# Two-layer modulated transformer: GLU feed-forward, sparse attention, S5 and pooling mixers

A Trainium2 kernel in Tile, and a series of changes to it. Each change is traced through the code, then its result is given.

The kernel is written as Python generators that `Sched` runs at build time against a cost model; the order in which they issue instructions is the program order, since `manual_schedule` is on. `loader` brings weight blocks through two raw slots, and `splitter` turns each into a high and a low F32R part, which `mm3` (or `proj_t`) multiplies in three matmuls into a PSUM bank. `startup` builds the first modulation and normalised input, after which each layer runs a feed-forward, a mixer and a second feed-forward. `Ev` objects and `Slots` decide when a generator may issue; Tile then orders each access behind the earlier accesses to the same tile that it conflicts with, adding semaphores where they are needed. Tiles are named by tag, and with `bufs=1` a tag's next tile gets its slot only after the earlier one is released.

## The inputs

The reference program's inputs, by name, type and shape:

~~~text
x: float32 [1, 512, 1024]
c: float32 [1, 1024]
ada_w: float32 [2, 1024, 9216]
ada_b: float32 [2, 9216]
norm_ffn1: float32 [2, 1024]
ffn1_w_in: float32 [2, 1024, 5632]
ffn1_w_out: float32 [2, 2816, 1024]
norm_mix: float32 [2, 1024]
w_in: float32 [2, 1024, 1816]
w_out: float32 [2, 1024, 1024]
out_norm: float32 [2, 1024]
pool_w: float32 [2, 4, 64, 64]
pool_b: float32 [2, 4, 64]
pool_scale: float32 [2, 256]
q_norm: float32 [2, 64]
k_norm: float32 [2, 3, 64]
cmp_pe: float32 [2, 2, 32, 64]
cmp_k_w1: float32 [2, 2048, 128]
cmp_k_w2: float32 [2, 128, 64]
cmp_v_w1: float32 [2, 2048, 128]
cmp_v_w2: float32 [2, 128, 64]
s5_lam_re: float32 [2, 16, 64]
s5_lam_im: float32 [2, 16, 64]
s5_log_dt: float32 [2, 16]
s5_b_re: float32 [2, 16, 64, 16]
s5_b_im: float32 [2, 16, 64, 16]
s5_c_re: float32 [2, 16, 16, 64]
s5_c_im: float32 [2, 16, 16, 64]
s5_d: float32 [2, 16, 16]
glu_w: float32 [2, 256, 256]
glu_b: float32 [2, 256]
norm_ffn2: float32 [2, 1024]
ffn2_w_in: float32 [2, 1024, 5632]
ffn2_w_out: float32 [2, 2816, 1024]
~~~

## The kernel

This version passes the check below. Parts that the changes do not touch are left out, as marked.

~~~python
import heapq
import math
from contextlib import ExitStack
import numpy as np
import concourse.bass as bass
import concourse.tile as tile
from concourse import mybir
from concourse._compat import with_exitstack
import concourse._compat as _compat
def _warn_once_fixed(msg, *args, **kwargs):
    kwargs.pop("level", None)
    pass
_compat.warn_once_per_call_stack = _warn_once_fixed
_compat.log.warn_once_per_call_stack = _warn_once_fixed
try:
    import concourse.bass as _b
    _b.log.warn_once_per_call_stack = _warn_once_fixed
except Exception:
    pass
F32 = mybir.dt.float32
F32R = mybir.dt.float32r
BF16 = mybir.dt.bfloat16
AF = mybir.ActivationFunctionType
OP = mybir.AluOpType
AX = mybir.AxisListType
S, D, DEPTH = 512, 1024, 2
DFF = 2816
NF = DFF // 128
N_IN = 1816
EPS = 1e-6
NEG = -1e30
PE_SH = 2
ARR = 700.0
CHUNKS = (6, 6, 6, 4)
HALVES = ((0, 256), (256, 512))
E_F32 = float(np.float32(math.e))
E_LN_ERR = 1.0 - math.log(float(np.float32(math.e)))
SP = {}
_o = 0
for _n, _w in (("n1", 8), ("nm", 8), ("n2", 8), ("adab", 72), ("ogp", 2), ("ogn", 4), ("ogs", 2),
               ("pb", 2), ("psc", 2), ("glub", 2), ("s5d", 8), ("lre", 8), ("lim", 8), ("ldt", 8),
               ("qg", 64), ("kg", 128), ("kcg", 64)):
    SP[_n] = (_o, _o + _w)
    _o += _w
NSP = _o
MP = {}
_o = 0
for _n, _w in (("poolw", 256), ("gluw", 512), ("w2", 128), ("pe", 64)):
    MP[_n] = (_o, _o + _w)
    _o += _w
NMP = _o
CS = {}
# ... lines 53 to 57 left out
NCS = _o
C_POOL, C_Q, C_KV, C_GATE, C_S5 = 0, 256, 768, 1536, 1560
def stream_plan():
    plan = []
    for l in range(DEPTH):
        for w in (1, 2):
            if w == 2:
# ... lines 65 to 71 left out
                for grp in ((0, 1, 6, 7), (2, 3, 4, 5)):
                    for dg in range(2):
                        for i in range(2):
                            plan.append(("wo", l, (grp[2 * i], dg)))
            f0 = 0
            for n in CHUNKS:
# ... lines 78 to 86 left out
def unit_cols(u):
    return 280 * (u[2][2] - u[2][1]) if u[0] == "q" and u[2][0] == 1 else 1024
# ... lines 89 to 95 left out
    def rows(m, n):
        return m.reshape(n, 128, m.shape[1]).transpose(1, 0, 2)
# ... lines 98 to 126 left out
def cols8(v):
    return v.reshape(-1, 128).T
def pack_w1(inp):
    w = np.stack([inp["cmp_k_w1"], inp["cmp_v_w1"]], 1)
    return np.ascontiguousarray(w.reshape(DEPTH, 2, 16, 128, 128).transpose(0, 1, 3, 2, 4).reshape(DEPTH, 2, 128, 2048))
def pack_small(inp):
# ... lines 133 to 135 left out
    for l in range(DEPTH):
        def put(name, v):
            a, b = SP[name]
            sp[l, :, a:b] = v
# ... lines 140 to 151 left out
        put("s5d", np.tile(d, (1, 4)).T)
# ... lines 153 to 179 left out
    def put(name, v):
        a, b = CS[name]
        c[:, a:b] = v
# ... lines 183 to 196 left out
    def tables(pos):
        ang = pos.astype(np.float32)[:, None] * inv[None, :]
        cs, sn = np.cos(ang).astype(np.float32), np.sin(ang).astype(np.float32)
        return np.concatenate([cs, cs], 1), np.concatenate([-sn, sn], 1)
# ... lines 201 to 210 left out
SLACK = 1200.0
NSLACK = 500.0
LAT = {"pe": 150.0, "act": 100.0, "dve": 100.0, "pool": 120.0}
class Ev:
    def __init__(self):
        self.t = None
        self.w = []
class Sched:
    def __init__(self):
        self.now = 0.0
        self.heap = []
        self.seq = 0
        self.free = {}
    def push(self, t, g):
        self.seq += 1
        heapq.heappush(self.heap, (max(t, self.now), self.seq, g))
    def spawn(self, g):
        self.push(self.now, g)
    def set(self, ev, t=None):
        ev.t = self.now if t is None else max(t, self.now)
        for g in ev.w:
            self.push(ev.t, g)
        ev.w = []
# ... lines 234 to 248 left out
    def use(self, eng, cost):
        end = max(self.now, self.free.get(eng, 0.0)) + cost
        self.free[eng] = end
        return end + LAT[eng]
class Slots:
    def __init__(self, sch, names, fifo=False):
        self.s = sch
        self.free = [(0.0, n) for n in names]
        self.wait = []
        self.fifo = fifo
    def take(self, n=1, keep=0):
        ev = None
        while len(self.free) < n + keep or (self.fifo and self.wait and self.wait[0] is not ev):
            if ev is None or not self.fifo:
                ev = Ev()
                self.wait.append(ev)
            else:
                ev.t = None
            yield ev
        if self.fifo and ev is not None:
            self.wait.remove(ev)
        self.free.sort(key=lambda e: e[0])
        got, self.free = self.free[:n], self.free[n:]
        if self.fifo and self.wait:
            self.s.set(self.wait[0])
        if got[-1][0] > self.s.now:
            yield got[-1][0]
        return [g[1] for g in got]
    def get(self, keep=0):
        r = yield from self.take(1, keep)
        return r[0]
    def put(self, n, t):
        self.free.append((t, n))
        if self.fifo:
            if self.wait:
                self.s.set(self.wait[0])
        else:
            w, self.wait = self.wait, []
            for ev in w:
                self.s.set(ev)
@with_exitstack
def kernel_body(ctx, tc, xT, c, ada, ws, sp, mp, bc, w1, c_cols, ada_pe, cst, out):
    nc = tc.nc
    ctx.enter_context(tc.manual_schedule())
    sb = ctx.enter_context(tc.tile_pool(name="sb", bufs=1))
    ps = ctx.enter_context(tc.tile_pool(name="ps", bufs=1, space=bass.MemoryType.PSUM))
    K = Sched()
    cnt = [0]
    def sbt(shape, dt, tag):
        cnt[0] += 1
        return sb.tile(shape, dt, name=f"s{cnt[0]}", tag=tag)
    def width(ap):
        n = 1
        for d in ap.shape[1:]:
            n *= d
        return n
    table = ["", {AF.Copy, AF.Identity, AF.Square}]
    TABLES = {AF.Silu: {AF.Silu, AF.Sin, AF.Tanh}, AF.Gelu_apprx_tanh: {AF.Gelu_apprx_tanh, AF.Tanh},
              AF.Exp: {AF.Exp, AF.Tanh}, AF.Tanh: {AF.Tanh}, AF.Sin: {AF.Sin}}
    base = {AF.Copy, AF.Identity, AF.Square}
    def inps(*aps):
        return 68 if any(isinstance(a, bass.AP) and a.space == bass.MemoryType.PSUM for a in aps) else 0
    def act(o, i, func=AF.Copy, **kw):
        nc.scalar.activation(o, i, func, **kw)
        cost = (51 if inps(i) else 93) + 0.833 * width(i) + (93 if "accum_out" in kw else 0)
        if func not in base and func not in table[1]:
            table[1] = base | TABLES[func]
            cost += 1283
        return K.use("act", cost)
    def tt(o, a, b, op):
        nc.vector.tensor_tensor(o, a, b, op)
        return K.use("dve", 65 + inps(a, b) + 1.045 * width(o))
    def stt(o, a, s, b, op0, op1, **kw):
        nc.vector.scalar_tensor_tensor(o, a, s, b, op0=op0, op1=op1, **kw)
        return K.use("dve", 65 + inps(a, b) + 1.045 * width(o))
    def ts(o, a, s1, s2, op0, op1=None):
        if op1 is None:
            nc.vector.tensor_scalar(o, a, s1, None, op0=op0)
        else:
            nc.vector.tensor_scalar(o, a, s1, s2, op0=op0, op1=op1)
        return K.use("dve", 65 + inps(a) + (1.045 if inps(a) or width(o) >= 64 else 0.6) * width(o))
    def vcopy(o, a):
        nc.vector.tensor_copy(o, a)
        return K.use("dve", 65 + inps(a) + (1.045 if inps(a) else 0.55) * width(o))
    def red(o, i, op, axis=AX.X):
        nc.vector.tensor_reduce(o, i, axis=axis, op=op)
        return K.use("dve", 65 + inps(i) + 1.045 * width(i))
    def recip(o, i):
        nc.vector.reciprocal(o, i)
        return K.use("dve", 70 + 6.4 * width(o))
    def ptt(o, a, b, op):
        nc.gpsimd.tensor_tensor(o, a, b, op)
        if op == OP.pow:
            return K.use("pool", 300 + 165.0 * width(o))
        return K.use("pool", 150 + 2.1 * width(o))
    def pts(o, a, s1, s2=None, op0=OP.mult, op1=OP.mult):
        if s2 is None:
            nc.gpsimd.tensor_scalar(o, a, s1, None, op0=op0)
        else:
            nc.gpsimd.tensor_scalar(o, a, s1, s2, op0=op0, op1=op1)
        return K.use("pool", (245 if isinstance(s1, bass.AP) else 140) + 0.9 * width(o))
    def mm(o, l, r, start=True, stop=True):
        nc.tensor.matmul(o, l, r, start=start, stop=stop)
        n = width(r)
        if l.dtype == F32R:
            return K.use("pe", max(107.0, 0.4217 * n))
        return K.use("pe", max(214.0, 1.67 * n))
    def mm3(o, wh, wl, ah, al, start, stop):
        mm(o, wh, ah, start, False)
        mm(o, wh, al, False, False)
        return mm(o, wl, ah, False, stop)
    def calm(t):
        return t + SLACK
    def tr(o, i, idn):
        nc.tensor.transpose(o, i, idn)
        return K.use("pe", 107.0)
    def f(ap):
        return ap.bitcast(F32)
# ... lines 367 to 369 left out
    def pbank(n):
        cnt[0] += 1
        return n, ps.tile([128, 512], F32, name=f"p{cnt[0]}", tag=n)
    def bank(keep=2):
        n = yield from banks.get(keep)
        return pbank(n)
    def wbank():
        n = yield from banks.get()
        return pbank(n)
    def wbank2():
        ns = yield from banks.take(2)
        return [pbank(n) for n in ns]
    def tmp(dt=F32):
        n = yield from tmps.get()
        return n, sbt([128, 512], dt, n)
    def tmpn(*dts):
        ns = yield from tmps.take(len(dts))
        return [(n, sbt([128, 512], dt, n)) for n, dt in zip(ns, dts)]
    def small():
        n = yield from smalls.get()
        return n, sbt([128, 16], F32, n)
# ... lines 391 to 397 left out
    def C(name):
        a, b = CS[name]
        return cs[:, a:b]
    def P_(l, name):
        a, b = SP[name]
        return spt[l][:, a:b]
# ... lines 404 to 406 left out
    for u in plan:
        offs.append(offs[-1] + 128 * unit_cols(u))
    raws = Slots(K, ["r0", "r1"])
    his = Slots(K, [f"wh{i}" for i in range(4)])
    los = Slots(K, [f"wl{i}" for i in range(4)])
    units = [dict(ev=Ev()) for _ in plan]
    dmax = [Ev() for _ in plan]
    wgate = {0: Ev(), 2: Ev(), 4: Ev()}
    def wsrc(i):
        n = unit_cols(plan[i])
        return bass.AP(tensor=ws.tensor, offset=ws.offset + offs[i], ap=[[n, 128], [1, n]])
    def dma(o, i, nbytes):
        nc.sync.dma_start(o, i)
        end = max(K.now + 2000.0, K.free.get("dma", 0.0)) + nbytes / 340.0
        K.free["dma"] = end
        return end
    def loader():
        for i, u in enumerate(plan):
            n = unit_cols(u)
            if i in wgate:
                yield wgate[i]
            rn = yield from raws.get()
            r = sbt([128, 1024], F32, rn)
            units[i].update(rn=rn, raw=r[:, :n])
            K.set(dmax[i], dma(r[:, :n], wsrc(i), n * 512))
            yield K.now
    def splitter():
        for i, u in enumerate(plan):
            yield dmax[i]
            d = units[i]
            n = unit_cols(u)
            hn = yield from his.get()
            hi = sbt([128, 1024], F32R, hn)[:, :n]
            t = act(hi, d["raw"])
            ln = yield from los.get()
            lo = sbt([128, 1024], F32R, ln)[:, :n]
            yield t
            t = (ptt if i in (2, 3) else tt)(lo, d["raw"], f(hi), OP.subtract)
            raws.put(d["rn"], t)
            d.update(hn=hn, ln=ln, hi=hi, lo=lo)
            K.set(d["ev"], t)
    upos = [0]
    def take(kind):
        i = upos[0]
        upos[0] += 1
        assert plan[i][0] == kind, (plan[i], kind)
        return units[i]
    def done(u, t):
        his.put(u["hn"], t)
        los.put(u["ln"], t)
    silu_c = {}
    def load_c(Kreg):
        cb = Kreg[:, 0:1024]
        yield dma(cb, bass.AP(tensor=c.tensor, offset=c.offset, ap=[[0, 128], [1, D]]), 128 * 4096)
        yield act(cb, cb, AF.Silu)
        silu_c["c"] = cb
    def ada_task(l, ms, slots, scr, pace, after):
        evs = {}
        todo = [(m, j) for m in ms for j in range(8)]
        depth = 4
        def issue(i):
            m, j = todo[i]
            r = m * 8 + j
            t = dma(slots[:, i % depth, :],
                    bass.AP(tensor=ada.tensor, offset=ada.offset + (l * 72 + r) * 128 * D, ap=[[D, 128], [1, D]]),
                    128 * 4096)
            evs[i] = t
        for i in range(min(depth - 1, len(todo))):
            issue(i)
        for i, (m, j) in enumerate(todo):
            if i + depth - 1 < len(todo):
                issue(i + depth - 1)
            yield evs[i]
            while K.free.get("dve", 0) > K.now and pace:
                yield K.free["dve"] + 50
            t = stt(scr, slots[:, i % depth, :], 1.0, silu_c["c"], OP.mult, OP.mult,
                    accum_out=mod[:, l, m, j:j + 1])
            yield max(t, K.now + pace)
            if j == 7:
                b = P_(l, "adab")[:, m * 8:(m + 1) * 8]
                yield tt(mod[:, l, m], mod[:, l, m], b, OP.add)
                if m % 3 == 1:
                    g = P_(l, ("n1", "nm", "n2")[m // 3])
                    yield stt(hsc[:, l, m // 3], mod[:, l, m], 1.0, g, OP.add, OP.mult)
                elif m % 3 == 2 and m != 5:
                    yield ts(mod[:, l, m], mod[:, l, m], 0.5, None, OP.mult)
                K.set(after[l, m])
    mod_ev = {(l, m): Ev() for l in range(DEPTH) for m in range(9)}
    def rstd_of(ms, n):
        return ptt(ms, ms, halfneg[:, :n], OP.pow)
    def bcast_rstd(rs, nb, dg, o, slack=0):
        for j in range(nb):
            t = ts(dg[:, j * 128:(j + 1) * 128], ident, rs[:, j:j + 1], None, OP.mult)
        yield t + slack
        return mm(o, ones, dg[:, :nb * 128])
    state = {}
    def new_norm(l, idx, order=(0, 1)):
        st = dict(l=l, idx=idx, order=order, spans=[(h, HALVES[h]) for h in order], hev=[[Ev() for _ in range(8)] for _ in range(2)],
                  xev=[[Ev() for _ in range(8)] for _ in range(2)])
        return st
# ... lines 507 to 538 left out
        def scaled(k):
            tq = t0[:, 256 * (k % 2):256 * (k % 2) + 256]
            t = stt(tq, x[:, k, lo:hi], hsc[:, l, idx, k:k + 1], pb[:, :256], OP.mult, OP.mult)
            if k == 7:
                banks.put(bn, t)
            return tq, t
# ... lines 545 to 560 left out
        def glu_mm(u, b, k, up, rng):
            lo, hi = rng
            hh, hl = st["h"]
            cc = slice((k % 4) * 256 + up * 128, (k % 4) * 256 + (up + 1) * 128)
            return mm3(b[:, lo:hi], u["hi"][:, cc], u["lo"][:, cc], hh[:, k, lo:hi], hl[:, k, lo:hi], k == 0, k == 7)
# ... lines 566 to 640 left out
    def x_update(b, d, rng, gcol, t, ev, R=None):
        yield t
        lo, hi = rng
        if R is None:
            t = stt(x[:, d, lo:hi], b[1][:, :hi - lo], gcol[:, d:d + 1], x[:, d, lo:hi], OP.mult, OP.add)
            banks.put(b[0], t)
        else:
            yield R["ev"]
            tn, t0 = yield from tmp()
            t = stt(t0[:, :hi - lo], b[1][:, :hi - lo], gcol[:, d:d + 1], R["R"], OP.mult, OP.mult)
            banks.put(b[0], t)
            yield t
            t = ptt(x[:, d, lo:hi], t0[:, :hi - lo], x[:, d, lo:hi], OP.add)
            tmps.put(tn, t)
        if ev is not None:
            K.set(ev, t)
    def out_halves(ufo, ah, al, aev, gcol, nxt, Rs):
        for half in nxt["order"]:
            lo, hi = HALVES[half]
            for dg in range(2):
                for di in range(4):
                    b = yield from bank()
                    for fi in range(4):
                        u = ufo[dg][fi // 2]
                        yield u["ev"]
                        yield aev[half * 4 + fi] if Rs is not None else aev[fi]
                        cc = slice((fi % 2) * 512 + di * 128, (fi % 2) * 512 + (di + 1) * 128)
                        t = mm3(b[1][:, :256], u["hi"][:, cc], u["lo"][:, cc], ah(fi)[:, lo:hi], al(fi)[:, lo:hi],
                                fi == 0, fi == 3)
                        yield t - 170
                    d = dg * 4 + di
                    K.spawn(x_update(b, d, (lo, hi), gcol, t, nxt["xev"][half][d], None if Rs is None else Rs[half]))
                if half == nxt["order"][1]:
                    for u in ufo[dg]:
                        done(u, t)
    def final_store(st):
        for half in range(2):
            lo, hi = HALVES[half]
            for d in range(8):
                yield st["xev"][half][d]
                dma(out[:, d, lo:hi], x[:, d, lo:hi], 128 * 1024)
    def s5_build(l, st, Kreg, Vreg):
        bcr = Kreg[:, 2048:3072].rearrange("p (m j c) -> p m j c", m=4, j=8)
        sm = Kreg[:, 3072:3584].rearrange("p (n j) -> p n j", j=8)
        t4 = Kreg[:, 3584:4096]
        yield dma(bcr.rearrange("p m j c -> p (m j c)"), bc[l], 128 * 4096)
        lre, lim = P_(l, "lre"), P_(l, "lim")
        n_ = [0]
        def new():
            n_[0] += 1
            assert n_[0] <= 64
            return sm[:, n_[0] - 1, :]
        def T(a, b, op):
            o = new()
            tt(o, a, b, op)
            return o
        def SC(a, s1, s2, op0, op1=None):
            o = new()
            ts(o, a, s1, s2, op0, op1)
            return o
        ebase = new()
        nc.vector.memset(ebase, E_F32)
        def expo(v):
            v = SC(v, -104.0, 88.7, OP.max, OP.min)
            o = new()
            ptt(o, ebase, v, OP.pow)
            return T(o, SC(v, E_LN_ERR, 1.0, OP.mult, OP.add), OP.mult)
        def cmul(ar, ai, br, bi):
            re = T(T(ar, br, OP.mult), T(ai, bi, OP.mult), OP.subtract)
            im = T(T(ar, bi, OP.mult), T(ai, br, OP.mult), OP.add)
            return re, im
        step = expo(P_(l, "ldt"))
        yield K.now + 500
        r1 = expo(T(lre, step, OP.mult))
        th = T(lim, step, OP.mult)
        yield K.now + 500
        magic = 12582912.0
        n1 = SC(SC(SC(th, 1.0 / (2 * math.pi), None, OP.mult), magic, None, OP.add), magic, None, OP.subtract)
        c1 = 6.28125
        c2 = float(np.float32(2 * math.pi - c1).view(np.int32) & ~0xFFF) if False else 0.0019350051879882812
        c3 = 2 * math.pi - c1 - c2
        for cc in (c1, c2, c3):
            o = new()
            stt(o, n1, -cc, th, OP.mult, OP.add)
            th = o
        th = SC(th, -math.pi, math.pi, OP.max, OP.min)
        ab = T(th, SC(th, -1.0, None, OP.mult), OP.max)
        yield K.now + 500
        sn, co = new(), new()
        act(sn, th, AF.Sin)
        hp = SC(ab, -1.0, math.pi / 2, OP.mult, OP.add)
        act(co, hp, AF.Sin)
        yield K.now + 1500
# ... lines 734 to 752 left out
        def bro(v, n):
            return v[:, :, None].to_broadcast([128, 8, n])
# ... lines 755 to 758 left out
        def cmulb(or_, oi, ar, ai, br, bi):
            ptt(tA, ar, bro(br, 32), OP.mult)
            yield ptt(tB, ai, bro(bi, 32), OP.mult)
            yield ptt(or_, tA, tB, OP.subtract)
            ptt(tA, ar, bro(bi, 32), OP.mult)
            yield ptt(tB, ai, bro(br, 32), OP.mult)
            yield ptt(oi, tA, tB, OP.add)
# ... lines 766 to 810 left out
    def mixer(l, st, nxt, s5):
# ... lines 812 to 815 left out
        def M(name):
            a, b = MP[name]
            return mpt[:, a:b]
# ... lines 819 to 841 left out
        y_ev = [Ev() for _ in range(4)]
        def proj_t(us, b, sl, n, last):
            hh, hl = st["h"]
            k = 0
            for i, u in enumerate(us):
                yield u["ev"]
                for j in range(u["hi"].shape[1] // n):
                    wh = u["hi"][:, j * n:(j + 1) * n]
                    wl = u["lo"][:, j * n:(j + 1) * n]
                    mm(b, hh[:, k, sl], wh, k == 0, False)
                    mm(b, hl[:, k, sl], wh, False, False)
                    t = mm(b, hh[:, k, sl], wl, False, k == 7)
                    yield t - 170
                    k += 1
                if last:
                    done(u, t)
            return t
# ... lines 859 to 882 left out
        def compress_post(kv, bn, b, t):
# ... lines 884 to 933 left out
            K.set(kc_ev, t)
        def qk_chain(bn, b, t, kind, blkno, ev):
            yield t
            pv = b[:, 0:256].rearrange("p (h c) -> p h c", h=4)
# ... lines 938 to 1003 left out
        def v_chain(bn, b, t, blkno):
            yield t
            src = b[:, 0:256].rearrange("p (r g c) -> p r g c", r=2, g=2)
            for r in range(2):
                t = act(vt[:, blkno, r, :, 0, :], src[:, r])
            yield t
            for r in range(2):
                t = tt(vt[:, blkno, r, :, 1, :], src[:, r], f(vt[:, blkno, r, :, 0, :]), OP.subtract)
            banks.put(bn, t)
            K.set(v_ev[blkno], t)
        def gate_chain(bn, b, t, blkno):
            yield t
            gt = gates[:, blkno, :]
            yield act(gt, b[:, 256:280], AF.Tanh, scale=0.5)
            K.set(g_ev[blkno], ts(gt, gt, 0.5, 0.5, OP.mult, OP.add))
# ... lines 1019 to 1021 left out
        U = area[:, 6:8, :].rearrange("p a (j c) -> p (a j) c", c=128)
# ... lines 1023 to 1252 left out
        for half in st["order"]:
# ... lines 1254 to 1258 left out
            for k in range(8):
# ... lines 1260 to 1272 left out
                for bi in range(2):
# ... lines 1274 to 1278 left out
                    yield t - 200
                if half == st["order"][1] and k % 4 == 3:
                    done(ucv[k // 4], t)
                    done(u, t)
            for bi in range(2):
                bno = 2 * half + bi
                K.spawn(qk_chain(kb_[bi][0], kb_[bi][1], t, "k", bno, k_ev[bno]))
            if half == st["order"][1]:
                K.spawn(blk_build(0, kcb, t))
                K.spawn(blk_build(1, vcb, t))
        us5 = [take("s5"), take("s5")]
        def a5_evac(bn, b, t, s):
            yield t
            t = act(a5[:, :, s, :], b[:, 0:256].rearrange("p (j c) -> p j c", j=8))
            banks.put(bn, t)
            K.set(a5_ev[s], t)
        for s in range(4):
            bn, b = yield from bank()
            t = yield from proj_t(us5, b[:, 0:256], bass.DynSlice(s, 128, 4), 256, s == 3)
            K.spawn(a5_evac(bn, b, t, s))
        K.spawn(s5_chain())
        yield from compress(0)
        pbs = []
        for i in range(2):
            b = yield from bank()
            pbs.append(b)
        hh, hl = st["h"]
        for k4 in range(2):
            u = take("pool")
            yield u["ev"]
            for k in range(4 * k4, 4 * k4 + 4):
                for i, b in enumerate(pbs):
                    cc = slice((k % 4) * 256 + i * 128, (k % 4) * 256 + (i + 1) * 128)
                    t = mm3(b[1], u["hi"][:, cc], u["lo"][:, cc], hh[:, k], hl[:, k], k == 0, k == 7)
                    yield t - 170
            done(u, t)
        K.spawn(pool_chain(pbs, t))
        yield from compress(1)
        ukb = [take("kb"), take("kb")]
        for bno in range(4):
            bn, b = yield from bank()
            t = yield from proj_t(ukb, b[:, 0:256], slice(bno * 128, (bno + 1) * 128), 256, bno == 3)
            K.spawn(v_chain(bn, b, t, bno))
        q_holder["q"] = sbt([128, 8, S], F32R, "Q")
        for qt in range(2):
            uq = [take("q") for _ in range(2 + qt)]
            n = 256 if qt == 0 else 280
            for bno in range(4):
                bn, b = yield from bank()
                t = yield from proj_t(uq, b[:, 0:n], slice(bno * 128, (bno + 1) * 128), n, bno == 3)
                if qt == 1:
                    yield from ()
                    K.spawn(gate_chain(bn, b, t, bno))
                K.spawn(qk_chain(bn, b, t, qt, bno, q_ev[qt][bno]))
        qt_ = q_holder["q"]
        P4 = []
        h_area = [sbt([128, 8, S], F32, "H0"), sbt([128, 8, S], F32, "H1")]
        pslots = Slots(K, [0, 1, 2, 3])
        ydst = []
        o_banks = {}
        o_left = {}
        o_first = {}
        nsa_ms = sbt([128, 4], F32, "nms")
        cmpmask = C("cmpmask").rearrange("p (b n) -> p b n", b=4)
        o_done = [Ev() for _ in range(4)]
        ndone, all_p = [0], Ev()
        def pv(bq, g, lhsT, ph, pl):
            key = (bq, g)
            o = o_banks[key]["bank"][1]
            last = o_left[key] == 1
            mm(o, lhsT, ph, not o_first[key], False)
            t = mm(o, lhsT, pl, False, last)
            o_first[key] = True
            o_left[key] -= 1
            if last and o_left[(bq, 1 - g)] == 0:
                K.set(o_done[bq], t)
            return t
        def att_group(bq, g, br):
            L = 128 * (bq + 1)
            for i in range(bq + 1):
                yield k_ev[i]
                yield v_ev[i]
            yield q_ev[0][bq]
            yield q_ev[1][bq]
            yield g_ev[bq]
            pi = yield from pslots.get()
            started[bq] += 1
            if started[bq] == 4:
                K.set(passed[bq])
            Pt = h_area[pi // 2][:, 4 * (pi % 2):4 * (pi % 2) + 4, :]
            mn, ms = yield from small()
            nmax, ssum, coef = ms[:, 0:4], ms[:, 4:8], ms[:, 8:12]
            mask = C("mask")[:, 512 - L:512]
            todo = []
            for r in range(4):
                tn, sm = yield from tmp()
                bn, b = yield from wbank()
                ql = qt_[:, 2 * r + g, bq * 128:(bq + 1) * 128]
                mm(b[:, :L], ql, kst[:, 0, 2 * br + g, :L], True, False)
                t = mm(b[:, :L], ql, kst[:, 1, 2 * br + g, :L], False, True)
                yield t
                nc.vector.tensor_tensor_reduce(sm[:, :L], b[:, :L], mask, -0.125, 3.0e38, OP.add, OP.min, nmax[:, r:r + 1])
                t = K.use("dve", 133 + 1.045 * L)
                banks.put(bn, t)
                yield t
                t = act(Pt[:, r, :L], sm[:, :L], AF.Exp, bias=nmax[:, r:r + 1], scale=-1.0, accum_out=ssum[:, r:r + 1])
                tmps.put(tn, t)
            yield t
            recip(coef, ssum)
            gi = g * 12 + 1 + br
            yield tt(coef, coef, gates[:, bq, gi:gi + 10:3], OP.mult)
            for r in range(4):
                t = pts(Pt[:, r, :L], Pt[:, r, :L], coef[:, r:r + 1], 1.0)
            smalls.put(mn, t)
            yield t
            for kb in range(bq + 1):
                (n1, ph), (n2, pl) = yield from tmpn(F32R, F32R)
                bn, b = yield from wbank()
                for r in range(4):
                    t = tr(b[:, r * 128:(r + 1) * 128], Pt[:, r, kb * 128:(kb + 1) * 128], ident)
                if kb == bq:
                    pslots.put(pi, t)
                    ndone[0] += 1
                    if ndone[0] == 16:
                        K.set(all_p)
                yield t
                yield act(ph, b)
                t = tt(pl, b, f(ph), OP.subtract)
                banks.put(bn, t)
                yield t
                yield from get_o(bq, g)
                t = pv(bq, g, vt[:, kb, br, g].rearrange("p a c -> p (a c)"), ph, pl)
                tmps.put(n1, t)
                tmps.put(n2, t)
        def cmp_group(bq):
            yield kc_ev
            yield vc_ev
            yield q_ev[0][bq]
            yield q_ev[1][bq]
            yield g_ev[bq]
            (tn, s), (n1, ph), (n2, pl) = yield from tmpn(F32, F32R, F32R)
            bn, b = yield from wbank()
# ... lines 1421 to 1433 left out
            yield red(ms[:, 0:8], sv, OP.max)
            yield ptt(sv, sv, ms[:, 0:8][:, :, None].to_broadcast([128, 8, 32]), OP.subtract)
            yield act(s[:, 0:256], s[:, 0:256], AF.Exp, scale=0.125)
            red(ms[:, 0:8], sv, OP.add)
            recip(ms[:, 0:8], ms[:, 0:8])
# ... lines 1439 to 1465 left out
        def o_finish(bq):
            yield o_done[bq]
            (tn, o), (un, u0) = yield from tmpn(F32, F32)
            for g in range(2):
                bn, b = o_banks[bq, g]["bank"]
                r = slice(g * 64, (g + 1) * 64)
                yield act(u0[0:64, :], b[64:128, :])
                t = tt(o[r, :], b[0:64, :], u0[0:64, :], OP.add)
# ... lines 1474 to 1485 left out
            yield max(t, t2)
            while "y" not in nsa_y:
                yield nsa_y["ev"]
            y = nsa_y["y"]
            tok = slice(bq * 128, (bq + 1) * 128)
            ov = o.rearrange("p (r c) -> p r c", r=4)
            yield act(y[:, 0:4, tok], ov)
            t = tt(y[:, 4:8, tok], ov, f(y[:, 0:4, tok]), OP.subtract)
            tmps.put(tn, t)
            half = bq // 2
            nsa_n[half] += 1
            if nsa_n[half] == 2:
                for i in range(4):
                    K.set(aev_n[half * 4 + i], t)
                mcol = nsa_ms[:, 2 * half:2 * half + 2]
                yield rstd_of(mcol, 2)
                (dn, dg), = yield from tmpn(F32)
                bn, b = yield from wbank()
                t = yield from bcast_rstd(mcol, 2, dg, b[:, 0:256])
                tmps.put(dn, t)
                yield t
                r_t = nsa_y["r"][:, half * 256:(half + 1) * 256]
                t = act(r_t, b[:, 0:256])
                banks.put(bn, t)
                Rs[half]["R"] = r_t
                K.set(Rs[half]["ev"], t)
        nsa_y["ev"] = Ev()
        def nsa_area():
            yield s5y_ev
            nsa_y["y"] = sbt([128, 12, S], F32R, "A")
            nsa_y["r"] = sbt([128, S], F32, "ST")
            K.set(nsa_y["ev"])
        K.spawn(nsa_area())
        att_ev = [Ev() for _ in range(4)]
        passed = [Ev() for _ in range(4)]
        started = [0] * 4
        def get_o(bq, g):
            e = o_banks.get((bq, g))
            if e is None:
                e = o_banks[bq, g] = dict(ev=Ev())
                e["bank"] = yield from bank()
                K.set(e["ev"])
            else:
                yield e["ev"]
        def attention():
            for bq in (3, 2, 1, 0):
                for g in range(2):
                    o_left[bq, g] = 2 * (bq + 1) + 1
                    o_first[bq, g] = False
                K.spawn(cmp_group(bq))
                for g in range(2):
                    for br in range(2):
                        K.spawn(att_group(bq, g, br))
                K.spawn(o_finish(bq))
                yield passed[bq]
            yield all_p
            K.set(nxt["gate"])
        K.spawn(attention())
        g2 = mod[:, l, 5]
        ufo = [[take("wo") for _ in range(2)] for _ in range(2)]
        unf = [[take("wo") for _ in range(2)] for _ in range(2)]
        yield pooly_ev
        yield s5y_ev
        yp, y5 = q_holder["ypool"], q_holder["ys5"]
        ph_ = lambda fi, lo: (yp if fi < 2 else y5)[:, fi % 2, lo, :]
        for dg in range(2):
            for di in range(4):
                b = yield from bank()
                for fi in range(4):
                    u = ufo[dg][fi // 2]
                    yield u["ev"]
                    cc = slice((fi % 2) * 512 + di * 128, (fi % 2) * 512 + (di + 1) * 128)
                    t = mm3(b[1], u["hi"][:, cc], u["lo"][:, cc], ph_(fi, 0), ph_(fi, 1), fi == 0, fi == 3)
                    yield t - 170
                K.spawn(x_update(b, dg * 4 + di, (0, S), g2, t, None))
            for u in ufo[dg]:
                done(u, t)
        yield from out_halves(unf, lambda fi: nsa_y["y"][:, fi, :], lambda fi: nsa_y["y"][:, 4 + fi, :], aev_n,
                              g2, nxt, Rs)
    def alloc_s5():
        return dict(keep=sbt([128, 3, 8], F32, f"kp"), E=sbt([128, 2, 8, 128], F32, "SE"),
                    A=sbt([128, 2, 8, 5, 32], F32, "SA"), T=sbt([128, 8, 128], F32, "ST"))
    def startup(st, Kreg, Qreg, Vreg, ccol):
        cb, scr = Kreg[:, 0:1024], Kreg[:, 1024:2048]
        area = sbt([128, 6, D], F32, "A")
        e8, a8, t4 = sbt([128, 2, D], F32, "SE"), sbt([128, 2560], F32, "SA"), sbt([128, D], F32, "ST")
        slots = [Qreg[:, i, :] for i in range(4)] + [Vreg[:, 0:1024], Vreg[:, 1024:2048], area[:, 4], area[:, 5],
                 e8[:, 0], e8[:, 1], a8[:, 0:1024], a8[:, 1024:2048], t4, Kreg[:, 2048:3072], Kreg[:, 3072:4096]]
        xr = area[:, 0:4].rearrange("p a (b s) -> p (a b) s", b=2)
        got = {}
        x_k = []
        def src(m, k):
            if m == 0 and k < PE_SH:
                return ada_pe[k]
            return bass.AP(tensor=ada.tensor, offset=ada.offset + (m * 8 + k) * 128 * D, ap=[[D, 128], [1, D]])
        def issue(m, k):
            i = len(got)
            got[m, k] = (slots[i % len(slots)], dma(slots[i % len(slots)], src(m, k), 1 << 19) + ARR)
        for k in range(8):
            x_k.append(dma(x[:, k, :], xT[:, k, :], 1 << 18) + ARR)
        t_cc = dma(ccol, c_cols, 4096) + ARR
        dma(spt[0], sp[0], 128 * NSP * 4)
        t_c = dma(cb, bass.AP(tensor=c.tensor, offset=c.offset, ap=[[0, 128], [1, D]]), 1 << 19) + ARR
        dma(cs[:, 0:128], cst[:, 0:128], 1 << 16)
        issue(0, 0)
# ... lines 1591 to 1597 left out
        b1 = sbt([128, 8], F32, "b1")
        st["h"] = (sbt([128, 8, S], F32R, "H0"), sbt([128, 8, S], F32R, "H1"))
        hh, hl = st["h"]
        r_ev = Ev()
        m_ev = [[Ev() for _ in range(8)] for _ in range(2)]
        g_ev = [Ev() for _ in range(8)]
        silu_c["c"] = cb
        def loads():
            K.set(wgate[0])
            yield dmax[1]
            for k in range(1, 4):
                issue(0, k)
                issue(1, k)
                K.set(g_ev[k])
            K.set(wgate[2])
            yield dmax[3]
            for k in range(4, 8):
                issue(0, k)
                if k < 7:
                    issue(1, k)
                    K.set(g_ev[k])
            yield K.now
            yield m_ev[0][0]
            issue(1, 7)
            K.set(g_ev[7])
            K.set(wgate[4])
        def stats():
# ... lines 1625 to 1628 left out
                else:
                    b = (sq, sq2)[k % 2]
                    yield act(b, x[:, k, :], AF.Square)
                    t = tt(acc, acc, b, OP.add)
            yield t
            for j in range(4):
                t = mm(rb[:, j:j + 1], acc[:, j * 128:(j + 1) * 128], ones[:, 0:1])
            yield t
            mn, ms = yield from small()
            yield ts(ms[:, 0:4], rb[:, 0:4], 1.0 / D, EPS, OP.mult, OP.add)
            yield rstd_of(ms[:, 0:4], 4)
            t = yield from bcast_rstd(ms, 4, sq, rb)
            smalls.put(mn, t)
            yield t
            t = tt(xr[:, 0], x[:, 0], rb, OP.mult)
            t1 = act(rs, rb)
            K.set(x_r[0], t)
            yield t1
            for k in range(1, 8):
                t = ptt(xr[:, k], x[:, k], rs, OP.mult)
                K.set(x_r[k], t)
                yield t
        x_r = [Ev() for _ in range(8)]
        def mods(m, k):
            kc = slice(k, k + 1)
            yield g_ev[k]
            w, t = got[m, k]
            yield t
            if m == 0 and k < PE_SH:
                p = (pb, pc)[k % 2]
                for j in range(8):
                    t = mm(p[:, k:k + 1], w[:, j * 128:(j + 1) * 128], ccol[:, j:j + 1], j == 0, j == 7)
                yield t
                t = tt(mod[:, 0, 0, kc], p[:, kc], P_(0, "adab")[:, kc], OP.add)
            else:
                t = stt(scr, w, 1.0, cb, OP.mult, OP.mult, accum_out=mod[:, 0, m, kc])
                if m == 0:
                    t = tt(mod[:, 0, m, kc], mod[:, 0, m, kc], P_(0, "adab")[:, kc], OP.add)
                else:
                    t = ts(hsc[:, 0, 0, kc], mod[:, 0, 1, kc], b1[:, kc], P_(0, "n1")[:, kc], OP.add, OP.mult)
            K.set(m_ev[m][k], t)
        K.set(g_ev[0])
        K.spawn(loads())
        K.spawn(stats())
        yield t_cc
        act(ccol, ccol, AF.Silu)
        ts(b1, P_(0, "adab")[:, 8:16], 1.0, None, OP.add)
        yield t_c
        yield act(cb, cb, AF.Silu)
        for k in range(8):
            for m in (1, 0):
                K.spawn(mods(m, k))
        for k in range(8):
            yield x_r[k]
            yield m_ev[1][k]
            yield m_ev[0][k]
            tq = (acc, sq2)[k % 2]
            yield act(tq, xr[:, k], AF.Identity, bias=mod[:, 0, 0, k:k + 1], scale=hsc[:, 0, 0, k:k + 1])
            yield act(hh[:, k, :], tq)
            t = tt(hl[:, k, :], tq, f(hh[:, k, :]), OP.subtract)
            K.set(st["hev"][0][k], t)
        banks.put(pn, t)
        banks.put(pm, t)
        banks.put(pr, t)
        for n in names:
            tmps.put(n, t)
        dma(cs[:, 128:], cst[:, 128:], 128 * (NCS - 128) * 4)
        dma(spt[1], sp[1], 128 * NSP * 4)
        K.set(mod_ev[0, 0])
        K.set(mod_ev[0, 1])
        K.set(started)
    started = Ev()
    def main():
# ... lines 1702 to 1720 left out
                def build0(s5=s5, Kreg=Kreg):
                    yield started
                    s5.update(alloc_s5())
                    yield from s5_build(0, s5, Kreg, V0)
# ... lines 1725 to 1743 left out
                K.spawn(ada_task1(Qreg, Kreg))
                nx = new_norm(l + 1, 0)
                for half in range(2):
                    K.spawn(norm_half(nx, half))
            else:
                nx = new_norm(l, 0)
                K.spawn(final_store(nx))
            yield from ffn(l, 2, st, nx)
            if l == 0:
                yield ada_done[1]
            st = nx
    ada_done = [Ev(), Ev()]
    def ada_task0(Qreg, Kreg):
        scr = Kreg[:, 1024:2048]
        yield started
        yield from ada_task(0, [2, 3, 4, 5, 6, 7, 8], Qreg, scr, 2500, mod_ev)
        K.set(ada_done[0])
    def ada_task1(Qreg, Kreg):
        yield K.now + 30000
        yield from load_c(Kreg)
        yield from ada_task(1, list(range(9)), Qreg, Kreg[:, 1024:2048], 2500, mod_ev)
        K.set(ada_done[1])
    done_ev = Ev()
    def whole():
        yield from main()
        K.set(done_ev)
    K.spawn(whole())
    K.run()
    assert done_ev.t is not None
_OUT = ((128, 8, S), "float32")
def pack(inputs):
# ... lines 1775 to 1777 left out
    return {
# ... lines 1779 to 1787 left out
        "in_adap_dram": np.ascontiguousarray(
            inp["ada_w"][0][:, :PE_SH * 128].reshape(8, 128, PE_SH, 128).transpose(2, 1, 0, 3)).reshape(PE_SH, 128, D),
        "in_cst_dram": pack_consts(),
    }
def kernel(**inputs):
# ... lines 1793 to 1798 left out
    args = [nc.dram_tensor(n, a.shape, _mybir.dt.from_np(a.dtype), kind="ExternalInput").ap()
            for n, a in arrays.items()]
    args.append(nc.dram_tensor("out_0_dram", _OUT[0], _mybir.dt.float32, kind="ExternalOutput").ap())
# ... lines 1802 to 1807 left out
~~~

## The check

Each version is built for the chip and then run in the instruction-level simulator with its race detector on. The run must end, and the outputs must be finite and agree with the reference within bounds. A version can fail by a data race (a PSUM bank conflict among them), a semaphore race, a deadlock, NaN or inf, wrong values, a read of memory that it has not written, or a refusal by the build. The simulator fills memory that was never written with NaN and refuses most reads of bytes that still belong to an earlier tile. Tile gives a tile its slot at its first write; tiles of one tag take their slots in the order in which the code first writes them, while other ready work may be reordered; a deadlock over slots is found when the kernel is built.

## Change 1, to the kernel above

~~~diff
--- before.py
+++ after.py
@@ -29,8 +29,12 @@
 N_IN = 1816
 EPS = 1e-6
 NEG = -1e30
-PE_SH = 2
+PE_SH = 1
+POOL_SH = (4, 5, 6)
+POOL_LO = (0,1)
 ARR = 700.0
+ADA_WAIT = 8000.0
+S5_WAIT = 50000.0
 CHUNKS = (6, 6, 6, 4)
 HALVES = ((0, 256), (256, 512))
 E_F32 = float(np.float32(math.e))
~~~

The change lowers PE_SH from 2 to 1, so one column block fewer of the first shift modulation goes through the matmul path, and adds four constants. Two things are to be checked: whether block k=1, now read from ada and reduced by stt against cb, fills mod[:, 0, 0, 1:2] correctly, and whether in_adap_dram and the banks pb and pc stay consistent with PE_SH.

`mods(0, 1)` no longer meets `m == 0 and k < PE_SH`, so it runs `stt(scr, w, 1.0, cb, OP.mult, OP.mult, accum_out=mod[:, 0, m, kc])` and then the add of `adab`. `src(0, 1)` gives the 128 by 1024 block at offset 1*128*D. The task waits on `g_ev[1]`, set after `issue(0, 1)`, and `cb` has passed `AF.Silu` before any `mods` is spawned. Each partition's 1024 products sum to one value, the bias follows on the same column, and only then does `m_ev[0][1]` release the reader. Column 1 is complete when it is read.

`in_adap_dram` slices 128 columns; (8, 128, 1, 128) and (1, 128, 1024) both hold 131072 elements, the DRAM tensor takes `a.shape`, and `src` indexes only `ada_pe[0]`. `p = (pb, pc)[k % 2]` is now evaluated for k=0 alone, where eight matmuls fill `pb` column 0 and `tt` reads that column; `mods` neither writes nor reads `pc` any more, and a tile that is never written takes no slot. `m_ev[0][0]`, which `issue(1, 7)` awaits, is still set there. The four constants are plain assignments. Packing, indexing and banks agree.

Verdict: it passes the check.

Result: the version passed the check.

## Change 2, on top of change 1

This one passes the check and is taken as given; a later change starts from it.

~~~diff
--- before.py
+++ after.py
@@ -445,7 +445,7 @@
             ln = yield from los.get()
             lo = sbt([128, 1024], F32R, ln)[:, :n]
             yield t
-            t = (ptt if i in (2, 3) else tt)(lo, d["raw"], f(hi), OP.subtract)
+            t = (ptt if i in POOL_LO else tt)(lo, d["raw"], f(hi), OP.subtract)
             raws.put(d["rn"], t)
             d.update(hn=hn, ln=ln, hi=hi, lo=lo)
             K.set(d["ev"], t)
@@ -687,6 +687,7 @@
         bcr = Kreg[:, 2048:3072].rearrange("p (m j c) -> p m j c", m=4, j=8)
         sm = Kreg[:, 3072:3584].rearrange("p (n j) -> p n j", j=8)
         t4 = Kreg[:, 3584:4096]
+        yield K.now + S5_WAIT
         yield dma(bcr.rearrange("p m j c -> p (m j c)"), bc[l], 128 * 4096)
         lre, lim = P_(l, "lre"), P_(l, "lim")
         n_ = [0]
@@ -1324,20 +1325,9 @@
             t = yield from proj_t(ukb, b[:, 0:256], slice(bno * 128, (bno + 1) * 128), 256, bno == 3)
             K.spawn(v_chain(bn, b, t, bno))
         q_holder["q"] = sbt([128, 8, S], F32R, "Q")
-        for qt in range(2):
-            uq = [take("q") for _ in range(2 + qt)]
-            n = 256 if qt == 0 else 280
-            for bno in range(4):
-                bn, b = yield from bank()
-                t = yield from proj_t(uq, b[:, 0:n], slice(bno * 128, (bno + 1) * 128), n, bno == 3)
-                if qt == 1:
-                    yield from ()
-                    K.spawn(gate_chain(bn, b, t, bno))
-                K.spawn(qk_chain(bn, b, t, qt, bno, q_ev[qt][bno]))
         qt_ = q_holder["q"]
         P4 = []
-        h_area = [sbt([128, 8, S], F32, "H0"), sbt([128, 8, S], F32, "H1")]
-        pslots = Slots(K, [0, 1, 2, 3])
+        pslots = Slots(K, [])
         ydst = []
         o_banks = {}
         o_left = {}
@@ -1346,6 +1336,13 @@
         cmpmask = C("cmpmask").rearrange("p (b n) -> p b n", b=4)
         o_done = [Ev() for _ in range(4)]
         ndone, all_p = [0], Ev()
+        h_rel = [0, 0.0]
+        def h_slots():
+            for tag in ("H0", "H1"):
+                ht = sbt([128, 8, S], F32, tag)
+                for i in range(2):
+                    P4.append(ht[:, 4 * i:4 * i + 4, :])
+                    pslots.put(len(P4) - 1, h_rel[1])
         def pv(bq, g, lhsT, ph, pl):
             key = (bq, g)
             o = o_banks[key]["bank"][1]
@@ -1363,18 +1360,17 @@
                 yield k_ev[i]
                 yield v_ev[i]
             yield q_ev[0][bq]
-            yield q_ev[1][bq]
-            yield g_ev[bq]
             pi = yield from pslots.get()
             started[bq] += 1
             if started[bq] == 4:
                 K.set(passed[bq])
-            Pt = h_area[pi // 2][:, 4 * (pi % 2):4 * (pi % 2) + 4, :]
+            Pt = P4[pi]
             mn, ms = yield from small()
             nmax, ssum, coef = ms[:, 0:4], ms[:, 4:8], ms[:, 8:12]
             mask = C("mask")[:, 512 - L:512]
             todo = []
             for r in range(4):
+                yield q_ev[r // 2][bq]
                 tn, sm = yield from tmp()
                 bn, b = yield from wbank()
                 ql = qt_[:, 2 * r + g, bq * 128:(bq + 1) * 128]
@@ -1389,6 +1385,7 @@
                 tmps.put(tn, t)
             yield t
             recip(coef, ssum)
+            yield g_ev[bq]
             gi = g * 12 + 1 + br
             yield tt(coef, coef, gates[:, bq, gi:gi + 10:3], OP.mult)
             for r in range(4):
@@ -1401,7 +1398,8 @@
                 for r in range(4):
                     t = tr(b[:, r * 128:(r + 1) * 128], Pt[:, r, kb * 128:(kb + 1) * 128], ident)
                 if kb == bq:
-                    pslots.put(pi, t)
+                    if pi > 2:
+                        pslots.put(pi, t)
                     ndone[0] += 1
                     if ndone[0] == 16:
                         K.set(all_p)
@@ -1516,8 +1514,16 @@
         nsa_y["ev"] = Ev()
         def nsa_area():
             yield s5y_ev
-            nsa_y["y"] = sbt([128, 12, S], F32R, "A")
             nsa_y["r"] = sbt([128, S], F32, "ST")
+            first = sbt([128, 12, S], F32, "A")
+            for i in range(3):
+                P4.append(first[:, 4 * i:4 * i + 4, :])
+                pslots.put(i, K.now)
+            h_rel[0] += 1
+            if h_rel[0] == 2:
+                h_slots()
+            yield o_done[3]
+            nsa_y["y"] = sbt([128, 8, S], F32R, "A")
             K.set(nsa_y["ev"])
         K.spawn(nsa_area())
         att_ev = [Ev() for _ in range(4)]
@@ -1545,6 +1551,19 @@
             yield all_p
             K.set(nxt["gate"])
         K.spawn(attention())
+        for qt in range(2):
+            uq = [take("q") for _ in range(2 + qt)]
+            n = 256 if qt == 0 else 280
+            for bno in (3, 2, 1, 0):
+                bn, b = yield from bank()
+                t = yield from proj_t(uq, b[:, 0:n], slice(bno * 128, (bno + 1) * 128), n, bno == 0)
+                if qt == 1:
+                    yield from ()
+                    K.spawn(gate_chain(bn, b, t, bno))
+                K.spawn(qk_chain(bn, b, t, qt, bno, q_ev[qt][bno]))
+        h_rel[:] = [h_rel[0] + 1, t]
+        if h_rel[0] == 2:
+            h_slots()
         g2 = mod[:, l, 5]
         ufo = [[take("wo") for _ in range(2)] for _ in range(2)]
         unf = [[take("wo") for _ in range(2)] for _ in range(2)]
@@ -1645,9 +1664,9 @@
             smalls.put(mn, t)
             yield t
             t = tt(xr[:, 0], x[:, 0], rb, OP.mult)
-            t1 = act(rs, rb)
             K.set(x_r[0], t)
-            yield t1
+            yield t + 100
+            yield act(rs, rb)
             for k in range(1, 8):
                 t = ptt(xr[:, k], x[:, k], rs, OP.mult)
                 K.set(x_r[k], t)
@@ -1665,7 +1684,11 @@
                 yield t
                 t = tt(mod[:, 0, 0, kc], p[:, kc], P_(0, "adab")[:, kc], OP.add)
             else:
-                t = stt(scr, w, 1.0, cb, OP.mult, OP.mult, accum_out=mod[:, 0, m, kc])
+                if m == 0 and k in POOL_SH:
+                    yield ptt(w, w, cb, OP.mult)
+                    yield act(w, w, accum_out=mod[:, 0, m, kc])
+                else:
+                    t = stt(scr, w, 1.0, cb, OP.mult, OP.mult, accum_out=mod[:, 0, m, kc])
                 if m == 0:
                     t = tt(mod[:, 0, m, kc], mod[:, 0, m, kc], P_(0, "adab")[:, kc], OP.add)
                 else:
~~~

## Change 3, to the kernel above

~~~diff
--- before.py
+++ after.py
@@ -1359,8 +1359,6 @@
                 yield k_ev[i]
                 yield v_ev[i]
             yield q_ev[0][bq]
-            yield q_ev[1][bq]
-            yield g_ev[bq]
             pi = yield from pslots.get()
             started[bq] += 1
             if started[bq] == 4:
~~~

The change removes from att_group the waits on q_ev[1][bq] and g_ev[bq], leaving q_ev[0][bq] as its only wait on the q projections. Two things are to be checked: whether the qt_ slices for r of 2 and 3 are written before the score matmuls read them, and whether gates[:, bq] holds its final values before the tt into coef reads it.

`ql = qt_[:, 2 * r + g, bq * 128:(bq + 1) * 128]` takes heads 0 to 3 for r of 0 and 1, and heads 4 to 7 for r of 2 and 3. The first four come from the chains of `qt` 0, the others from `qt` 1. The chain for `qt` 1, `bno` 3 is spawned last and begins with `yield t`; with no yield between, `attention()` is spawned and starts bq=3 first. Of the Q events its `att_group`s wait only for `q_ev[0][3]`, four projections older, and issue the r=2 matmul before that last chain has written heads 4 and 5. Tile orders a read only behind writes already issued, so nothing holds the matmul.

`gate_chain` for block 3 resumes at the end of the last projection. Every score matmul is charged to "pe" after that projection, so each exp follows the tanh on "act", and the final `ts` is issued before `recip`. The gates hold.

The fault is in `qt_`: the matmul reads Q bytes that still belong to the tag's earlier tile. A chip would score stale data too.

Verdict: it reads memory that it has not written, or goes out of bounds.

Result: the version read memory that it had not written, or went out of bounds.

~~~text
RuntimeError: Attempt to read data for sbuf tensor s463_3897 (id: 337) accessed memory that's potentially conflicting with
  - s362_2916 (line 299, id: 273)
~~~

## Change 4, on top of change 2

~~~diff
--- before.py
+++ after.py
@@ -1385,7 +1385,6 @@
                 tmps.put(tn, t)
             yield t
             recip(coef, ssum)
-            yield g_ev[bq]
             gi = g * 12 + 1 + br
             yield tt(coef, coef, gates[:, bq, gi:gi + 10:3], OP.mult)
             for r in range(4):
@@ -1398,8 +1397,7 @@
                 for r in range(4):
                     t = tr(b[:, r * 128:(r + 1) * 128], Pt[:, r, kb * 128:(kb + 1) * 128], ident)
                 if kb == bq:
-                    if pi > 2:
-                        pslots.put(pi, t)
+                    pslots.put(pi, t)
                     ndone[0] += 1
                     if ndone[0] == 16:
                         K.set(all_p)
@@ -1710,7 +1708,7 @@
             yield m_ev[1][k]
             yield m_ev[0][k]
             tq = (acc, sq2)[k % 2]
-            yield act(tq, xr[:, k], AF.Identity, bias=mod[:, 0, 0, k:k + 1], scale=hsc[:, 0, 0, k:k + 1])
+            act(tq, xr[:, k], AF.Identity, bias=mod[:, 0, 0, k:k + 1], scale=hsc[:, 0, 0, k:k + 1])
             yield act(hh[:, k, :], tq)
             t = tt(hl[:, k, :], tq, f(hh[:, k, :]), OP.subtract)
             K.set(st["hev"][0][k], t)
@@ -1783,6 +1781,7 @@
     def ada_task0(Qreg, Kreg):
         scr = Kreg[:, 1024:2048]
         yield started
+        yield K.now + ADA_WAIT
         yield from ada_task(0, [2, 3, 4, 5, 6, 7, 8], Qreg, scr, 2500, mod_ev)
         K.set(ada_done[0])
     def ada_task1(Qreg, Kreg):
~~~

The change removes att_group's wait on g_ev[bq], returns every score slot to pslots, drops a yield in startup, and delays ada_task0 by ADA_WAIT. Two things are to be checked: whether gate_chain has written gates[:, bq] before the tt into coef reads it, and whether no group uses slots 0 to 2 of first once y occupies tag A.

`gate_chain` is spawned just ahead of the `qt` 1 `qk_chain` and both begin by waiting for the same `t`, so the tanh is issued before `q_ev[1][bq]` can be set. The exps of r=2 and 3 wait for that event, and `yield t` ahead of `recip` waits for the last exp, which ends after the tanh. The `ts` on `gt` is issued by then, and Tile orders the `tt` behind it. The gates hold.

`first` is one tile of tag A, one buffer, cut into slots 0 to 2. Seven slots serve sixteen groups, so nine groups run on returned slots, now including these three. When `o_left[3, 0]` and `o_left[3, 1]` have gone from 9 to 0, y is created under tag A and `o_finish(3)` issues `yield act(y[:, 0:4, tok], ov)`. A lower-bq group on a returned third issues its exp into `Pt` after that.

The write of y waits for `first`; `first` waits for that exp; the exp sits behind y on ScalarE, whose program order `manual_schedule` keeps. Behind it stall `act(hi, d["raw"])`, starving the loader's raw slots, and ScalarE reads of PSUM such as `act(ph, b)`, so PSUM banks are not freed.

Verdict: it deadlocks.

Result: the version deadlocked.

~~~text
DeadlockException: Deadlock detected!
Tile s911_6013 (needed by I-6014, InstDMACopy from kernel.py::423) is waiting for a slot of tag 'r1' of pool 'sb' (bufs=1); all of that tag's slots are held by s716_5133.
Tile s736_5200 (needed by I-5354, InstActivation from kernel.py::316) is waiting for a slot of tag 'A' of pool 'sb' (bufs=1); all of that tag's slots are held by s522_4335.
Tile p788_5382 (needed by I-5383, InstMatmult from kernel.py::355) is waiting for a slot of tag 'b7' of pool 'ps' (bufs=1); all of that tag's slots are held by p782_5361.
If the tiles on a line above must be live at the same time, raise bufs= for their tag or give some of them another tag.
  line 1828, in kernel: with _tile.TileContext(nc) as tc:
~~~
